# A change to a kernel

A Trainium2 kernel in raw Bass. Each change is traced through the code before it is run; then its result is given, and at the end why.

## The inputs

From the reference program:

~~~python
D_MODEL = 1024
BATCH = 1
SEQ = 256
DEPTH = 2
GRID_W = 64
N_Q_HEADS = 8
N_KV_HEADS = 2
HEAD_DIM = 64
Q_BLOCK = 128
ROPE_THETA = 10000.0
ATTN_WIDTH = N_Q_HEADS * HEAD_DIM
KV_WIDTH = N_KV_HEADS * HEAD_DIM
SGU_GROUPS = 8
SGU_WIDTH = 512
SGU_GROUP_DIM = SGU_WIDTH // SGU_GROUPS
SGU_CHUNK = 128
Q_END = ATTN_WIDTH
K_END = Q_END + KV_WIDTH
V_END = K_END + KV_WIDTH
Z_END = V_END + 2 * SGU_WIDTH
GA_END = Z_END + D_MODEL
IN_COLS = GA_END + D_MODEL
N_EXPERTS = 64
TOP_K = 8
N_GROUPS = 8
TOPK_GROUPS = 4
EXPERT_FF = 256
SHARED_FF = 256
ROUTED_SCALE = 2.5
MOE_BLOCK = 128
ALPHA = (2 * DEPTH) ** 0.25
BETA = (8 * DEPTH) ** -0.25
CTX_LEN = 256
N_MIXERS = 2
N_ATT = (DEPTH + 1) // 2
N_RWKV = DEPTH // 2
ATT_Q_HEADS = D_MODEL // HEAD_DIM
ATT_KV_HEADS = ATT_Q_HEADS // 4
ATT_GROUP = ATT_Q_HEADS // ATT_KV_HEADS
WINDOW = 128
BLOCK = 128
ROPE_BASE = 10000.0
RWKV_HEADS = D_MODEL // HEAD_DIM
DECAY_LORA = 64
ICLR_LORA = 64
GATE_LORA = 128
D_FF = 4 * D_MODEL
def setup_inputs(seed=0):
    out = dict(first_inputs(seed))
    for name, value in second_inputs(seed + 1).items():
        if name != "x":
            out[name + "_2"] = value
    return out
def setup_inputs(seed=0):
    import zlib
    import numpy as np
    out = dict(_drawn_inputs(seed))
    spreads = {}
    factors = {'q_scale': 8.0,
     'k_scale': 8.0,
     'sgu_ln_g': 8.0,
     'sgu_ln_b': 8.0,
     'b_spatial': 8.0,
     'w_branch_a': 2.785,
     'att_q_gain_2': 8.0,
     'att_k_gain_2': 8.0,
     'att_sink_2': 8.0,
     'rwkv_w1_2': 5.009,
     'rwkv_w2_2': 4.826,
     'rwkv_gn_g_2': 2.769,
     'rwkv_gn_b_2': 28.036}
    for name, (base, spread) in spreads.items():
        noise = np.random.default_rng([zlib.crc32(name.encode()), seed]).standard_normal(out[name].shape)
        drawn = base * np.exp(spread * noise) if base else spread * noise
        out[name] = jnp.asarray(drawn.astype(out[name].dtype))
    for name, factor in factors.items():
        out[name] = (out[name] * factor).astype(out[name].dtype)
    return out
~~~

## The kernel

This version passes the check below. Parts that the changes do not touch are left out, as marked.

~~~python
import math
from itertools import chain, groupby
from contextlib import ExitStack
import numpy as np
import concourse.bass as bass
from concourse import mybir
from concourse.alu_op_type import AluOpType as ALU
ACT = mybir.ActivationFunctionType
F32 = mybir.dt.float32
F32R = mybir.dt.float32r
AX = mybir.AxisListType.X
ALPHA = 4.0 ** 0.25
# ... lines 13 to 19 left out
FIRST = (16, 17, 18, 19)
# ... lines 21 to 37 left out
    def __init__(self):
        self.known, self.counting = {}, True
# ... lines 40 to 44 left out
    def __init__(self, sem, at):
        self.sem, self.at, self.n = sem, at, 0
    def __call__(self, key=None, by=1):
# ... lines 48 to 56 left out
    def __init__(self, tiles):
        self.tiles, self.of = tiles, {}
        self.restart()
    def restart(self):
        self.freed, self.turn, self.among = [() for _ in self.tiles], 0, range(8)
    def take(self, key, *freed):
        i = self.among[self.turn % len(self.among)]
        self.turn += 1
        return self.hold(i, key, *freed)
    def hold(self, i, key, *freed):
        old, self.freed[i], self.of[key] = self.freed[i], freed, self.tiles[i]
        return self.tiles[i], old
class Slots:
    def __init__(self, tiles, places, landed):
        self.places, self.tiles, self.landed, self.of, self.at = places, tiles, landed, {}, {}
        self.restart()
    def restart(self):
        self.used, self.turn, self.size = [() for _ in self.tiles], 0, NRING
    def take(self, key, used):
        i = self.turn % self.size
        self.turn = i + 1
        old, self.used[i], self.of[key], self.at[key] = self.used[i], used, self.tiles[i], self.places[i]
        return i, self.tiles[i], old
# ... lines 80 to 89 left out
    def __init__(self, e, done):
        self.e, self.done = e, done
    def act(self, out, in_, func, key=None, bias=0.0, scale=1.0, accum=None):
        more = {} if accum is None else {"accum_out": accum}
        self.e.wait_ge(*self.done.now())
        self.e.activation(out, in_, func, bias=bias, scale=scale, **more).then_inc(*self.done(key))
    def cp(self, out, in_, key=None):
        self.act(out, in_, ACT.Copy, key)
    def fma(self, out, in_, scale, bias, key=None):
        self.act(out, in_, ACT.Identity, key, bias=bias, scale=scale)
class VectorSteps:
    def __init__(self, e, done):
        self.e, self.done = e, done
    def tt(self, out, a, b, op, key=None):
        self.e.wait_ge(*self.done.now())
        self.e.tensor_tensor(out, a, b, op).then_inc(*self.done(key))
    def stt(self, out, a, s, b, op0, op1, key=None):
        self.e.wait_ge(*self.done.now())
        self.e.scalar_tensor_tensor(out, a, s, b, op0, op1).then_inc(*self.done(key))
    def ts(self, out, a, s1, s2, op0, op1, key=None):
        more = (s1, None, op0) if op1 is None else (s1, s2, op0, op1)
        self.e.wait_ge(*self.done.now())
        self.e.tensor_scalar(out, a, *more).then_inc(*self.done(key))
    def fma(self, out, in_, scale, bias, key=None):
        self.ts(out, in_, scale, bias, ALU.mult, ALU.add, key)
    def red(self, out, a, op, key=None):
        self.e.wait_ge(*self.done.now())
        self.e.tensor_reduce(out, a, AX, op).then_inc(*self.done(key))
    def rcp(self, out, a, key=None):
        self.e.wait_ge(*self.done.now())
        self.e.reciprocal(out, a).then_inc(*self.done(key))
    def cp(self, out, a, key=None):
        self.e.wait_ge(*self.done.now())
        self.e.tensor_copy(out, a).then_inc(*self.done(key))
    def ms(self, out, value, key=None):
        self.e.wait_ge(*self.done.now())
        self.e.memset(out, value).then_inc(*self.done(key))
    def top8(self, out, a, key=None):
        self.e.wait_ge(*self.done.now())
        self.e.max(out, a).then_inc(*self.done(key))
    def drop8(self, out, vals, a, imm, key=None):
        self.e.wait_ge(*self.done.now())
        self.e.match_replace(out, vals, a, imm).then_inc(*self.done(key))
    def bns(self, out, a, key=None):
        self.e.wait_ge(*self.done.now())
        self.e.bn_stats(out, a).then_inc(*self.done(key))
    def bna(self, out, a, key=None):
        self.e.wait_ge(*self.done.now())
        self.e.bn_aggr(out, a).then_inc(*self.done(key))
    def scan(self, out, a, b, key=None):
        self.e.wait_ge(*self.done.now())
        self.e.tensor_tensor_scan(out, a, b, 0.0, ALU.mult, ALU.add).then_inc(*self.done(key))
def bc(a, dim, n):
    dims = [list(d) for d in a.ap]
    dims.insert(dim, [0, n])
    return bass.AP(a.tensor, a.offset, dims)
def f32(a):
    return a.bitcast(F32)
def group(pe, out, pairs, start=True, stop=True):
    ins = None
    for i, (a, b) in enumerate(pairs):
        ins = pe.matmul(out, a, b, start=start and i == 0, stop=stop and i == len(pairs) - 1)
    return ins
def program(nc, D, out):
    ctx = ExitStack()
    with ctx:
        def sb(name, n):
            return ctx.enter_context(nc.sbuf_tensor(name, [128, n], F32))
        at = Values()
        signals, reached = [], {}
        def signal(name):
            signals.append(Signal(ctx.enter_context(nc.semaphore(name)), at))
# ... lines 162 to 166 left out
        ident = sb("ident", 128)
# ... lines 168 to 182 left out
        psum = Banks([ctx.enter_context(nc.psum_tensor(f"ps{i}", [128, 512], F32)) for i in range(8)])
# ... lines 184 to 187 left out
        made = signal("pe_made")
# ... lines 189 to 198 left out
        VO = D["voff"]
# ... lines 200 to 209 left out
        def keep_warm(pe, b, n):
            for _ in range(n):
                pe.matmul(b[:, 0:256], ident[:, :], condr[:, 0:256], start=True, stop=True)
# ... lines 213 to 219 left out
        def load(sp, key, used, src, parts=None, also=()):
# ... lines 221 to 228 left out
        def freed(pe, old):
            for key in old:
                reach(pe, *at[key])
        def reach(pe, sem, n):
            if reached.get(sem, 0) < n:
                pe.wait_ge(sem, n)
                reached[sem] = n
        VECTORS = [(0, v) for v in range(6)] + [(1, v) for v in range(6)]
        FROM = (2, 8, 12)
        partial = [arena[:, ARENA - (NAHEAD + 1) * 2048 + i * 1024:ARENA - (NAHEAD + 1) * 2048 + i * 1024 + 1024] for i in range(2)]
        def pieces_at(l, i):
            first = 4 * FROM[l] + 2 * i
# ... lines 241 to 273 left out
        def mods_dve(dve, do, u):
            l, v = VECTORS[u]
            dve.wait_ge(*at["mod sums", u])
            if v in (2, 5):
                dve.wait_ge(*at["gate bias", l, v])
# ... lines 279 to 333 left out
        def later_mods_dve(dve, do, i):
            for w in range(len(LATER)):
# ... lines 336 to 340 left out
                if TURNS_AT[w] == i:
                    l, v = LATER[w]
                    view = psum.of["later turned", w][:, 0:256].rearrange("p (c j s r) -> p j c s r", c=2, j=4, s=2)[:, :, :, :, 0]
                    bias = vecs[:, VO[f"b2_{l}"] + v * 8:VO[f"b2_{l}"] + v * 8 + 8].rearrange("p (j c) -> p j c", c=2)
# ... lines 345 to 348 left out
        class Pump:
            def __init__(self, opens, closes=None):
                self.opens, self.closes, self.open, self.next = opens, closes, None, 0
# ... lines 352 to 410 left out
        def turned_pe(pe, l, which, ready):
            xk = XS[:, :].rearrange("p (t d k) -> p t k d", t=2, k=8)
            for k2 in range(4):
                _, old = psum.take(("turned", l, which, k2), ("turned out", l, which, 2 * k2 + 1))
# ... lines 415 to 425 left out
        def turned_out(eng, do, mine, dst, l, which):
            o = l * 32 + which * 16
            for k in range(8):
                if k // 2 % 2 != mine:
                    continue
                if k % 2 == 0:
                    eng.wait_ge(*at["turned", l, which, k // 2])
                do.fma(dst[:, k * 256:k * 256 + 256], psum.of["turned", l, which, k // 2][:, k % 2 * 256:k % 2 * 256 + 256],
                       mod1[:, o + 8 + k:o + 9 + k], mod1[:, o + k:o + k + 1], ("turned out", l, which, k))
        def turned_done(eng, l, which):
            eng.wait_ge(*at["turned out", l, which, 5])
            eng.wait_ge(*at["turned out", l, which, 7])
# ... lines 438 to 469 left out
                do.tt(s_, s_, t_, ALU.add)
        def rope_act(act, do, key, nt, nh):
            ss = small[:, 64:64 + nt * nh].rearrange("p (t h) -> p t h", t=nt)
# ... lines 473 to 643 stand in the diff
        def end(name, which, done):
            if at.counting:
                at.known["end", name, which] = done.now()
        class MixerMemory:
            def __init__(self):
                (self.hT, self.PQ, self.PQt, self.Z, self.GS, self.qT, self.kT, self.oaT, self.obT, self.yT,
                 self.PP, self.PT, self.gain, self.tabs, self.sg, self.sbv, self.lg, self.lb, self.ws, self.TM) = carve(
# ... lines 651 to 662 left out
                self.oav = self.oaT.rearrange("p (a t) -> p a t", a=4)
# ... lines 664 to 666 left out
        M = MixerMemory()
        def mixer_heads(l):
            return Heads(("mixer", l), [1] * 8,
# ... lines 670 to 676 stand in the diff
                ended(pool, before, "act", "dve", "pe")
            pool.dma_start(rw, D["router_w"][l]).then_inc(*tables["router"](None, 16))
            pool.dma_start(rb, D["router_b"][l].partition_broadcast(128)).then_inc(*tables["router"](("router", l), 16))
            for dst, src in ((M.gain, D["qk_gain"][l].partition_broadcast(128)), (M.tabs, D["rope1"]),
# ... lines 681 to 684 left out
                pool.dma_start(dst, src).then_inc(*tables["mixer"](("mixer", l), 16) if dst is M.ws else tables["mixer"](None, 16))
        def gate_bias(pool, l, v):
            if l:
                ended(pool, ("mixer" if v == 2 else "moe", 0), "dve")
            pool.dma_start(gate[v // 3], D["b_gate"][l][(v // 3) * 1024:(v // 3) * 1024 + 1024].partition_broadcast(128)) \
                .then_inc(*tables[f"gate_bias_{v}"](("gate bias", l, v), 16))
# ... lines 691 to 708 left out
        def mixer_pe(pe, pump, l):
# ... lines 710 to 761 left out
            for gg in range(2):
# ... lines 763 to 768 left out
                ins.then_inc(*made(("sgu", l, gg)))
            reach(pe, *at["gated", l])
            for a in range(2):
                b, old = psum.take(("obT", l, a), ("obT out", l, a))
                freed(pe, old)
                for s in range(2):
                    for t in range(2):
                        ins = pe.transpose(b[:, s * 256 + t * 128:s * 256 + t * 128 + 128],
# ... lines 777 to 783 stand in the diff
                wa = weights.of["w_ba", l, hf].rearrange("p (c n) -> p c n", c=4)
                wb = weights.of["w_bb", l, hf].rearrange("p (c n) -> p c n", c=4)
# ... lines 786 to 831 left out
        def mixer_dve(dve, pump, l):
# ... lines 833 to 859 left out
            dve.wait_ge(*at["mixer", l])
# ... lines 861 to 882 left out
            for gg in range(2):
                bs = vec(f"b_sp{l}")[:, 4 * gg:4 * gg + 4]
                tmp = M.TM[:, 512 + gg * 512:1024 + gg * 512].rearrange("p (t g d) -> p t g d", t=2, g=4)
                dve.wait_ge(*at["sgu", l, gg])
# ... lines 887 to 899 left out
            dve.wait_ge(*at["mixer", l])
# ... lines 901 to 915 left out
        class ExpertMemory:
            def __init__(self):
# ... lines 918 to 939 left out
        ACC = 4
        def over(eng, done, l, block):
            chosen = eng.value_load(flags[0:1, l * 32:l * 32 + 1], min_val=0, max_val=1)
            n, before, always = done.n, list(psum.freed), dict(reached)
# ... lines 944 to 948 left out
            with eng.Else():
                if n:
                    eng.wait_ge(done.sem, n)
                eng.sem_inc(done.sem, done.n - n)
# ... lines 953 to 965 left out
        def moe_pool(pool, l):
            ended(pool, ("mixer", l), "pe", "act", "dve")
            pool.dma_start(E.order, D["order"]).then_inc(*tables["order"](("order", l), 16))
            pool.dma_start(E.lg, D["ln2_g"][l].partition_broadcast(128)).then_inc(*tables["moe"](None, 16))
            pool.dma_start(E.lb, D["ln2_b"][l].partition_broadcast(128)).then_inc(*tables["moe"](("moe", l), 16))
        def expert_rows(eng, name, l, e, first=FIRST):
# ... lines 972 to 995 left out
        def moe_pe(pe, l):
# ... lines 997 to 1070 left out
            def places():
# ... lines 1072 to 1079 left out
            for p, new, Q, ks in rounds(l):
# ... lines 1081 to 1090 left out
                else:
                    _, old = psum.hold(1, ("st", l, 0), ("st out", l, 0))
# ... lines 1093 to 1254 left out
        def moe_dve(dve, l):
# ... lines 1256 to 1267 left out
            sums = E.HX[:, 0:512].rearrange("p (g d c) -> p g d c", g=16, d=4)
# ... lines 1269 to 1301 left out
            seats = gt[:, 208:216].rearrange("p (t e) -> p t e", t=2)
# ... lines 1303 to 1320 left out
            mine = mk.rearrange("p (t e) -> p t e", t=2)[:, :, FIRST[0]:FIRST[0] + len(FIRST)]
# ... lines 1322 to 1408 left out
        def norm_pe(pe, key, s, sq, *waits):
# ... lines 1410 to 1412 left out
            group(pe, b[:, 0:256], [(ones[:, :], sq[:, k, :]) for k in range(8)]).then_inc(*made((key, "squares", s)))
# ... lines 1414 to 1420 left out
        def norm_root(act, do, key, s, R):
            act.wait_ge(*at[key, "squares", s])
            do.act(R, psum.of[key, "squares", s][:, 0:256], ACT.Sqrt, (key, "root", s), bias=eps6[:, 0:1],
                   scale=1.0 / 1024)
# ... lines 1425 to 1479 left out
        def normed(eng, key, s):
            eng.wait_ge(*at[key, "normed", s, 6])
            eng.wait_ge(*at[key, "normed", s, 7])
# ... lines 1483 to 1487 left out
        class MlpMemory:
            def __init__(self, nseg):
                self.W = W = nseg * 256
                hT, h1, *self.sq = carve(0, 8 * W, 32 * W, *[2048] * nseg)
                *self.Rs, self.AB = carve(8 * W + 32 * W + 2048 * nseg, *[256] * nseg, 16)
                self.hT, self.sq = hT.rearrange("p (k t) -> p k t", k=8), [a.rearrange("p (k t) -> p k t", k=8) for a in self.sq]
                self.h1 = h1.rearrange("p (s k t) -> p k s t", s=nseg, k=32)
                self.last = range(nseg - 1, -1, -1)
# ... lines 1496 to 1558 left out
        def mlp_dve(dve, pump, l, nseg, before):
# ... lines 1560 to 1582 left out
                if s:
                    context_dve(dve, do)
# ... lines 1585 to 1591 stand in the diff
            def __init__(self):
                (self.hT, self.PQ, self.tm, self.qT, self.kT, self.PP, self.PT, self.gain, self.tabs, own, self.mask, self.sk,
                 self.R, self.AB, self.TM) = carve(
                    0, 4096, 6144, 5120, 4096, 2048, 4096, 1024, 128, 256, 512, 512, 16, 256, 16, 2048, end=ARENA - 4096)
                self.oT, = carve(ARENA - 4096, 4096)
                self.sq = [v8(self.PP[:, s * 2048:s * 2048 + 2048]) for s in range(2)]
                self.xT = self.qT[:, 0:2048]
                self.hv = v8(self.hT)
                self.PQv = self.PQ.rearrange("p (t n) -> p t n", t=4)
                self.q4 = self.PQv[:, :, 0:1280].rearrange("p t (h d) -> p t h d", h=20)
                self.t4 = self.tm.rearrange("p (t h d) -> p t h d", t=4, h=20)
                self.tb = self.tabs.rearrange("p (c t d) -> p c t d", c=2, t=2)
                self.own = own.rearrange("p (m c t d) -> p m c t d", m=2, c=2, t=2)
                self.qv = v8(self.qT)
                self.kv = self.kT.rearrange("p (a t) -> p a t", a=4)
                self.ov = v8(self.oT)
                self.mk = self.mask.rearrange("p (t n) -> p t n", t=2)
            def dst_of(self, s, k):
                return self.hv[:, k, s * 256:s * 256 + 256]
        B = AttentionMemory()
        def b_heads():
            return Heads("att", [1] * 16 + [2] * 16,
                         lambda h, t: B.qv[64 * (h % 2):64 * (h % 2) + 64, h % 16 // 2,
# ... lines 1615 to 1623 stand in the diff
            pool.dma_start(B.tabs, D["rope2"]).then_inc(*tables["attention"](None, 16))
            pool.dma_start(B.mask, D["mask"]).then_inc(*tables["attention"](None, 16))
            pool.dma_start(B.sk, D["sink"].partition_broadcast(128)).then_inc(*tables["attention"]("attention", 16))
# ... lines 1627 to 1643 left out
        def turning_pe(pe, s, src, warm=0):
# ... lines 1645 to 1657 left out
        def attention_pe(pe, pump):
# ... lines 1659 to 1691 left out
            def projected(mt, s, *done):
                w = weights.of["w_o", mt // 2].rearrange("p (k c) -> p k c", k=8)
                reach(pe, *at["w_o", mt // 2])
                b, old = psum.take(("attended", mt, s), ("attention added", mt, *done))
                freed(pe, old)
# ... lines 1697 to 1712 stand in the diff
        def attention_act(act):
            do = ScalarSteps(act, acted)
            act.wait_ge(*at["sum out", 1, 3])
# ... lines 1716 to 1718 left out
            norm_act(act, do, "qkv", 0, 0, 1, B.sq[1], B.R, B.AB, B.dst_of)
# ... lines 1720 to 1724 left out
            for i, t in BLOCKS:
# ... lines 1726 to 1730 left out
                if i != 5:
                    act.wait_ge(*at["head sums", i, t])
# ... lines 1733 to 1739 left out
        def attention_dve(dve, pump):
# ... lines 1741 to 1744 left out
            for k2 in (0, 2):
                dve.wait_ge(*at["columns", 0, k2])
                do.cp(B.xT[:, k2 * 512:k2 * 512 + 512], psum.of["columns", 0, k2][:, :], ("columns out", 0, k2))
            dve.wait_ge(*at["columns out", 0, 3])
            do.cp(XS[:, :], B.xT, "x turned")
            norm_dve(dve, do, "qkv", 0, 0, 0, B.sq[0], B.R, B.AB, B.dst_of)
            def halves(v):
                n = len(v.shape) - 1
# ... lines 1753 to 1758 stand in the diff
                for n in range(2):
                    for t in range(2):
                        do.tt(halves(B.own[:, m, 1, t])[n], halves(B.tb[:, 1, t])[n], halves(g)[1 - n], ALU.mult)
            for i, t in BLOCKS:
# ... lines 1763 to 1777 left out
                do.rcp(ss, ss)
                do.tt(x, x, bc(ss, 2, 64), ALU.mult, ("roped 2", i, t) if i < 4 else None)
                if i == 4:
                    do.cp(B.TM[:, t * 512:t * 512 + 512].rearrange("p (g r d) -> p g r d", g=4, r=2), bc(x, 2, 2),
                          ("roped 2", 4, t))
# ... lines 1783 to 1791 stand in the diff
                           ("attention added", mt, "context"))
            attend_dve(dve, pump, b_heads(), context_added)
# ... lines 1794 to 1797 left out
        class ScanMemory:
            def __init__(self):
# ... lines 1800 to 1825 left out
        class ScanBuffers:
            def __init__(self, d):
                (AR, BK, C, Ep, pc, GB, GK, GL0, GL1, Xn, Xt, Y, BN, KN, VN) = carve(
                    R.base + d * 9240, 1024, 1024, 512, 520, 16, 1024, 1024, *[512] * 8)
                self.AR, self.BK, self.GB, self.GK = (
                    a.rearrange("p (a e t) -> p a e t", a=8, e=2) for a in (AR, BK, GB, GK))
                self.GL = [v8(GL0), v8(GL1)]
                self.Xn, self.Xt, self.Y, self.C = (v8(a) for a in (Xn, Xt, Y, C))
                self.BKN, self.VU = [v8(BN), v8(KN)], [v8(VN), self.C]
                self.T, self.U1 = self.GL[0], self.Xn
                self.Ep = v8(Ep)
                self.after, self.until = (self.Ep[:, :, d:d + 64], self.Ep[:, :, 1 - d:65 - d])
                self.pc = [pc[:, i * 8:i * 8 + 8] for i in range(2)]
                c0 = d * 512
                self.mG = R.cs[:, c0:c0 + 128].rearrange("p (e t) -> p e t", e=2)
                self.level = [R.cs[:, c0 + 128 + 64 * i:c0 + 192 + 64 * i] for i in range(6)]
                self.I = R.cs[:, 1024:1088]
# ... lines 1843 to 1853 left out
        def between(beside, second, n):
            for i, _ in enumerate(beside):
                if i == n:
                    next(second)
                yield
# ... lines 1859 to 1895 left out
        def features_pe(pe, s):
# ... lines 1897 to 1899 left out
            def lora(name, src, m, n, low, nd):
# ... lines 1901 to 1905 left out
                group(pe, b[0:n, 0:256], [(w[:, k, :], src[:, k, :]) for k in range(8)]).then_inc(*made(("low " + name, s)))
# ... lines 1907 to 1933 left out
            ins.then_inc(*made(("kk sums", s)))
# ... lines 1935 to 1937 left out
            if s == 0:
                for d in range(2):
# ... lines 1940 to 1944 left out
                    group(pe, b[:, 0:256], [(w[:, k, :], R.xg[:, k, :]) for k in range(8)]).then_inc(*made(("gate low", d)))
# ... lines 1946 to 1961 left out
        def spread_pe(pe, key, rows, ready, warm=0):
            for j in range(4):
                _, old = psum.take((key, "spread", j), (key, "spread out", j))
# ... lines 1965 to 1973 left out
        def spread_dve(dve, do, key, dst, done=None):
# ... lines 1975 to 2090 left out
        def in_turn(s, first, second, beside=()):
            beside, late = iter(beside), 2 * s
# ... lines 2093 to 2105 left out
        def steps(s, d):
            order = list(chunks(d))
# ... lines 2108 to 2303 left out
            def out(dst, key):
                act.wait_ge(*at[key])
                do.cp(dst, bank(key), (key[0] + " out", *key[1:]))
# ... lines 2307 to 2766 left out
        at.counting = False
# ... lines 2768 to 2781 left out
    K, N = w.shape[0] // 128, w.shape[1]
# ... lines 2783 to 2789 left out
def layout(I):
    I = {k: np.asarray(v) for k, v in I.items()}
# ... lines 2792 to 2849 left out
    order = np.zeros((128, 353), np.float32)
    later = sorted(range(len(FIRST), 64), key=lambda e: (-CAPS[e], e))
    order[:, list(range(len(FIRST))) + later] = np.arange(64)
    bias = 63.0 - np.arange(64)
    bias[list(FIRST)] = 2.0 ** 20 * (len(FIRST) - np.arange(len(FIRST)))
# ... lines 2855 to 2871 left out
    first = cols_i(I["ada_w_2"][0])[0:20]
    rest = [I["ada_w_2"][l].reshape(128, 4, 2, 6, 1024).transpose(3, 1, 0, 2, 4).reshape(24, 128, 2048) for l in range(2)]
# ... lines 2874 to 2901 left out
    one = p[:, None] // 64 == np.arange(32)[None, :] % 2
    two = p[:, None] % 32 == p[None, :] // 64
# ... lines 2904 to 2914 left out
    parts.append(np.tile(np.eye(64, dtype=np.float32), (2, 1)))
# ... lines 2916 to 2931 left out
~~~

## The check

Each version is built for the chip and then run in the instruction-level simulator with its race detector on. The run must end, and the outputs must be finite and agree with the reference within bounds. A version can fail by a data race, a semaphore race, a deadlock, NaN or inf, wrong values, a read of memory that it has not written, or a refusal by the build. The simulator fills memory that was never written with NaN and refuses most reads of bytes that still belong to an earlier tile.

## Change 1, to the kernel above

~~~diff
--- before.py
+++ after.py
@@ -473,171 +473,188 @@
             act.wait_ge(*at["rms sum", key])
             do.act(ss, ss, ACT.Sqrt, ("rms root", key), bias=eps6[:, 0:1], scale=1.0 / 64)
         class Heads:
-            def __init__(self, name, spans, q, k, v, PP, PT, O, out, mask=None, sinks=None, warm=lambda h: 0):
-                self.name, self.spans, self.q, self.k, self.v, self.PT, self.out = name, spans, q, k, v, PT, out
-                self.mask, self.sinks, self.warm, self.n = mask, sinks, warm, len(spans)
+            def __init__(self, name, spans, q, k, v, PP, PT, RR, out, mask=None, sinks=None):
+                self.name, self.spans, self.q, self.k, self.v, self.out = name, spans, q, k, v, out
+                self.mask, self.sinks, self.n = mask, sinks, len(spans) // 2
                 w = 256 * max(spans)
                 self.P = [PP[:, i * w:i * w + w] for i in range(8)]
-                self.O = O.rearrange("p (g t n) -> p g t n", g=self.n // 8, t=2)
+                self.PT = [[[p[:, (g * 2 + x) * 512:(g * 2 + x) * 512 + 512] for x in range(2)] for g in range(max(spans))]
+                           for p in PT]
+                self.RR = [RR[:, i * 512:i * 512 + 512] for i in range(2)]
                 self.top, self.low, self.sums, self.rest = (small[:, o:o + 64] for o in (200, 264, 328, 392))
             def weights_of(self, h, t):
                 return self.P[(2 * h + t) % 8][:, 0:256 * self.spans[h]]
-            def sink(self, G):
-                o = 8 * (G % 2)
-                return bc(self.sinks[:, o:o + 8], 2, 2)
-            def order(self):
-                late, back = [], []
-                def used(h, g):
-                    yield "values", h, g
-                    if h % 8 == 7 and g == self.spans[h] - 1:
-                        yield "group", h // 8, 0
-                        back.append(h // 8)
-                def finish(h):
-                    for g in range(self.spans[h]):
-                        yield "turn", h, g
-                        late.append((h, g))
-                        if len(late) > 1:
-                            yield from used(*late.pop(0))
-                for h in range(self.n):
-                    yield "scores", h, 0
-                    yield "pump", h, 0
-                    if h % 8 == 7 and self.sinks is not None:
-                        yield "sinks", h // 8, 0
-                    if h > 1:
-                        yield from finish(h - 2)
-                    if back and h % 8 > 2:
-                        yield "back", back.pop(0), 0
-                yield from finish(self.n - 2)
-                yield from finish(self.n - 1)
-                yield from used(*late.pop(0))
-                for G in back:
-                    yield "back", G, 0
-            def buffer(self, h, g):
-                n = sum(self.spans[:h]) + g
-                places = [(hh, gg) for hh in range(self.n) for gg in range(self.spans[hh])]
-                return n % 2, places[n - 2] if n > 1 else None
+            def span(self, i):
+                return self.spans[2 * i] if 0 <= i < self.n else 0
+            def seats(self, i):
+                if self.span(i) == 1:
+                    return [(2 * i + x) % 3 for x in range(2)]
+                return range(4)
+            def others(self, i):
+                return (3, 4, 5) if self.span(min(i, self.n - 1)) == 1 else (4, 5)
+            def scores_of(self, h, t):
+                key = self.name, "s", h, 1 if self.spans[h] == 1 else t
+                b = psum.of[key]
+                return b[:, t * 256:t * 256 + 256] if self.spans[h] == 1 else b[:, :]
         def attend_pe(pe, pump, H, between=None):
             name = H.name
-            psum.among = range(6)
-            for what, h, g in H.order():
-                if what == "scores":
-                    nk = 256 * H.spans[h]
+            for i in range(H.n + 2):
+                psum.among = H.others(i)
+                if i < H.n:
+                    seats = H.seats(i)
+                    for x in range(2):
+                        for t in range(2):
+                            h = 2 * i + x
+                            if H.span(i) == 2:
+                                _, old = psum.hold(seats[2 * t + x], (name, "s", h, t), (name, "p", h, t))
+                                freed(pe, old)
+                            elif t:
+                                _, old = psum.hold(seats[x], (name, "s", h, 1), (name, "p", h, 1))
+                                freed(pe, old)
+                    masked = H.mask is not None and H.span(i) == 2
                     for t in range(2):
-                        b, old = psum.take((name, "s", h, t), (name, "p", h, t))
-                        freed(pe, old)
-                        if t == 0:
-                            keep_warm(pe, b, H.warm(h))
-                        masked = H.mask is not None and H.spans[h] > 1
-                        ins = pe.matmul(b[:, 0:nk], H.q(h, t), H.k(h), start=True, stop=not masked)
-                        if masked:
-                            o = 128 - 128 * t
-                            ins = pe.matmul(b[:, o:o + 128], ident[:, :], H.mask[:, t, o:o + 128], start=False, stop=True)
-                        ins.then_inc(*made((name, "s", h, t)))
-                elif what == "pump":
+                        for h in (2 * i, 2 * i + 1):
+                            ins = pe.matmul(H.scores_of(h, t), H.q(h, t), H.k(h), start=True, stop=not masked)
+                            if t and not masked:
+                                ins.then_inc(*made((name, "s", h, 1)))
+                    if masked:
+                        for h in (2 * i, 2 * i + 1):
+                            for t in range(2):
+                                o = 128 - 128 * t
+                                pe.matmul(H.scores_of(h, t)[:, o:o + 128], ident[:, :], H.mask[:, t, o:o + 128], start=False,
+                                          stop=True).then_inc(*made((name, "s", h, t)))
                     pump()
                     if between:
-                        between(h)
-                elif what == "turn":
-                    b, old = psum.take((name, "turned", h, g), (name, "turned out", h, g))
+                        between(i, 0)
+                for g in range(max(H.span(i - 1), H.span(i - 2))):
+                    if g < H.span(i - 1):
+                        for h in (2 * i - 2, 2 * i - 1):
+                            b, old = psum.take((name, "turned", h, g), (name, "turned out", h, g))
+                            freed(pe, old)
+                            reach(pe, *at[name, "p", h, 1])
+                            for c in range(2):
+                                for t in range(2):
+                                    o, kc = c * 256 + t * 128, (2 * g + c) * 128
+                                    ins = pe.transpose(b[:, o:o + 128], H.weights_of(h, t)[:, kc:kc + 128], ident[:, :])
+                            ins.then_inc(*made((name, "turned", h, g)))
+                    if g < H.span(i - 2):
+                        j, x0 = (i - 2) // 2, (i - 2) % 2 * 256
+                        if g == 0 and i % 2 == 0:
+                            _, old = psum.hold(6 + j % 2, (name, "o", j), (name, "o out", j))
+                            freed(pe, old)
+                        for h in (2 * i - 4, 2 * i - 3):
+                            reach(pe, *at[name, "turned out", h, g])
+                        for c in range(2):
+                            for x in range(2):
+                                h = 2 * i - 4 + x
+                                ins = pe.matmul(psum.of[name, "o", j][64 * x:64 * x + 64, x0:x0 + 256], H.v(h, 2 * g + c),
+                                                H.PT[i % 2][g][x][:, c * 256:c * 256 + 256], start=g == 0 and c == 0,
+                                                stop=g == H.span(i - 2) - 1 and c == 1)
+                        ins.then_inc(*made((name, "values", i - 2, g)))
+                if i > 1 and i % 2 == 0:
+                    j = i // 2 - 1
+                    b, old = psum.take((name, "shares", j), (name, "shares out", j))
                     freed(pe, old)
-                    reach(pe, *at[name, "p", h, 1])
-                    for c in range(2):
+                    reach(pe, *at[name, "inverse", j])
+                    for p in range(2):
                         for t in range(2):
-                            o, kc = c * 256 + t * 128, (2 * g + c) * 128
-                            ins = pe.transpose(b[:, o:o + 128], H.weights_of(h, t)[:, kc:kc + 128], ident[:, :])
-                    ins.then_inc(*made((name, "turned", h, g)))
-                elif what == "values":
-                    if h % 8 == 0 and g == 0:
-                        for t in range(2):
-                            _, old = psum.hold(6 + t, (name, "o", h // 8, t), (name, "o out", h // 8, t))
-                            freed(pe, old)
-                    ti = H.buffer(h, g)[0]
-                    reach(pe, *at[name, "turned out", h, g])
-                    for t in range(2):
-                        for c in range(2):
-                            o = ti * 512 + c * 256 + t * 128
-                            ins = pe.matmul(psum.of[name, "o", h // 8, t][:, h % 8 * 64:h % 8 * 64 + 64],
-                                            H.PT[:, o:o + 128], H.v(h, 2 * g + c), start=g == 0 and c == 0,
-                                            stop=g == H.spans[h] - 1 and c == 1)
-                    ins.then_inc(*made((name, "values", h, g)))
-                elif what == "back":
-                    for i in range(2):
-                        b, old = psum.take((name, "back", h, i), (name, "back out", h, i))
-                        freed(pe, old)
-                        for t in range(2):
-                            reach(pe, *at[name, "o out", h, t])
-                        for a in range(2):
-                            for t in range(2):
-                                o = (2 * i + a) * 128
-                                ins = pe.transpose(b[:, a * 256 + t * 128:a * 256 + t * 128 + 128],
-                                                   H.O[:, h, t, o:o + 128], ident[:, :])
-                        ins.then_inc(*made((name, "back", h, i)))
+                            for x in range(2):
+                                o = 8 * j + 4 * p + 2 * x + t
+                                by = H.sums[:, o:o + 1]
+                                by = bass.AP(by.tensor, by.offset, [list(by.ap[0]), [0, 64]])
+                                ins = pe.matmul(b[64 * x:64 * x + 64, p * 256 + t * 128:p * 256 + t * 128 + 128], by, ident[:, :],
+                                                start=True, stop=True)
+                    ins.then_inc(*made((name, "shares", j)))
+                if i < H.n:
+                    pump()
+                    if between:
+                        between(i, 1)
             psum.among = range(8)
-        def attend_out(eng, do, mine, H, what, h, g):
-            name = H.name
-            if what == "turn":
-                ti, before = H.buffer(h, g)
-                if ti == mine:
-                    if before:
-                        eng.wait_ge(*at[name, "values", *before])
-                    eng.wait_ge(*at[name, "turned", h, g])
-                    do.cp(H.PT[:, ti * 512:ti * 512 + 512], psum.of[name, "turned", h, g][:, 0:512],
-                          (name, "turned out", h, g))
-            if what == "back":
-                eng.wait_ge(*at[name, "back", h, mine])
-                do.cp(H.out(h)[:, 2 * mine:2 * mine + 2, :],
-                      psum.of[name, "back", h, mine][:, :].rearrange("p (a t) -> p a t", a=2), (name, "back out", h, mine))
         def attend_dve(dve, pump, H, between=None):
             do, name = VectorSteps(dve, formed), H.name
-            for what, h, g in H.order():
-                two = slice(2 * h, 2 * h + 2)
-                all_ = slice(16 * h, 16 * h + 16)
-                if what == "scores":
+            def turned_copy(h, g):
+                if h // 2 > 1:
+                    dve.wait_ge(*at[name, "values", h // 2 - 2, H.span(h // 2 - 2) - 1])
+                dve.wait_ge(*at[name, "turned", h, g])
+                do.cp(H.PT[h // 2 % 2][g][h % 2], psum.of[name, "turned", h, g][:, 0:512], (name, "turned out", h, g))
+            for i in range(H.n + 2):
+                for x in range(2):
+                    h = 2 * i + x
+                    two = slice(2 * h, 2 * h + 2)
+                    if i < H.n:
+                        if H.span(i) == 1:
+                            dve.wait_ge(*at[name, "s", h, 1])
+                            do.red(H.top[:, two], psum.of[name, "s", h, 1][:, :].rearrange("p (t k) -> p t k", t=2), ALU.max)
+                        else:
+                            for t in range(2):
+                                dve.wait_ge(*at[name, "s", h, t])
+                                do.red(H.top[:, 2 * h + t:2 * h + t + 1], H.scores_of(h, t), ALU.max)
+                        if H.sinks is None:
+                            do.ts(H.low[:, two], H.top[:, two], -0.125, None, ALU.mult, None, (name, "max", h))
+                        else:
+                            do.ts(H.low[:, two], H.top[:, two], -0.125, H.sinks[:, h % 16:h % 16 + 1], ALU.mult, ALU.min,
+                                  (name, "max", h))
+                        if x == 0:
+                            pump()
+                            if between:
+                                between(i, 0)
+                    if x < H.span(i - 1):
+                        turned_copy(2 * i - 2, x)
+                if H.sinks is not None and i % 2 and i < H.n:
+                    j = i // 2
+                    f = slice(8 * j, 8 * j + 8)
+                    do.tt(H.rest[:, f].rearrange("p (a t) -> p a t", t=2), H.low[:, f].rearrange("p (a t) -> p a t", t=2),
+                          bc(H.sinks[:, 4 * j % 16:4 * j % 16 + 4], 2, 2), ALU.subtract, (name, "rest", j))
+                if i > 1 and i % 2 == 0:
+                    j = i // 2 - 1
+                    f = slice(8 * j, 8 * j + 8)
+                    dve.wait_ge(*at[name, "p", 2 * i - 1, 1])
+                    if H.sinks is not None:
+                        dve.wait_ge(*at[name, "rest exp", j])
+                        do.tt(H.sums[:, f], H.sums[:, f], H.rest[:, f], ALU.add)
+                    do.rcp(H.sums[:, f], H.sums[:, f], (name, "inverse", j))
+                if i > 2 and i % 2:
+                    j = (i - 3) // 2
+                    dve.wait_ge(*at[name, "shares out", j])
+                    dve.wait_ge(*at[name, "values", i - 2, H.span(i - 2) - 1])
+                    do.tt(H.out(j), psum.of[name, "o", j][:, :].rearrange("p (a t) -> p a t", a=2),
+                          H.RR[j % 2].rearrange("p (a t) -> p a t", a=2), ALU.mult, (name, "o out", j))
+                if i < H.n:
+                    pump()
                     if between:
-                        between(h)
-                    for t in range(2):
-                        dve.wait_ge(*at[name, "s", h, t])
-                        do.red(H.top[:, 2 * h + t:2 * h + t + 1], psum.of[name, "s", h, t][:, 0:256 * H.spans[h]], ALU.max)
-                    if H.sinks is None:
-                        do.ts(H.low[:, two], H.top[:, two], -0.125, None, ALU.mult, None, (name, "max", h))
-                    else:
-                        i = h % 16
-                        do.ts(H.low[:, two], H.top[:, two], 0.125, H.sinks[:, i:i + 1], ALU.mult, ALU.max)
-                        do.ts(H.low[:, two], H.low[:, two], -1.0, None, ALU.mult, None, (name, "max", h))
-                elif what == "sinks":
-                    do.tt(H.rest[:, all_].rearrange("p (a t) -> p a t", t=2), H.sink(h),
-                          H.low[:, all_].rearrange("p (a t) -> p a t", t=2), ALU.add, (name, "rest", h))
-                elif what == "pump":
-                    pump()
-                elif what == "group":
-                    dve.wait_ge(*at[name, "p", 8 * h + 7, 1])
-                    if H.sinks is not None:
-                        dve.wait_ge(*at[name, "rest exp", h])
-                        do.tt(H.sums[:, all_], H.sums[:, all_], H.rest[:, all_], ALU.add)
-                    do.rcp(H.sums[:, all_], H.sums[:, all_])
-                    by = H.sums[:, all_].rearrange("p (a t) -> p a t", t=2)
-                    dve.wait_ge(*at[name, "values", 8 * h + 7, H.spans[8 * h + 7] - 1])
-                    for t in range(2):
-                        do.tt(H.O[:, h, t, :].rearrange("p (a v) -> p a v", a=8),
-                              psum.of[name, "o", h, t][:, :].rearrange("p (a v) -> p a v", a=8), bc(by[:, :, t], 2, 64),
-                              ALU.mult, (name, "o out", h, t))
-                attend_out(dve, do, 0, H, what, h, g)
+                        between(i, 1)
         def attend_act(act, H):
             do, name = ScalarSteps(act, acted), H.name
-            for what, h, g in H.order():
-                if what == "scores":
-                    act.wait_ge(*at[name, "max", h])
-                    if h > 3:
-                        act.wait_ge(*at[name, "turned", h - 4, H.spans[h - 4] - 1])
+            for i in range(H.n + 2):
+                for x in range(2):
+                    h = 2 * i + x
                     for t in range(2):
-                        i = 2 * h + t
-                        do.act(H.weights_of(h, t), psum.of[name, "s", h, t][:, 0:256 * H.spans[h]], ACT.Exp,
-                               (name, "p", h, t), bias=H.low[:, i:i + 1], scale=0.125, accum=H.sums[:, i:i + 1])
-                elif what == "sinks":
-                    all_ = slice(16 * h, 16 * h + 16)
-                    act.wait_ge(*at[name, "rest", h])
-                    do.act(H.rest[:, all_], H.rest[:, all_], ACT.Exp, (name, "rest exp", h))
-                attend_out(act, do, 1, H, what, h, g)
+                        if i < H.n:
+                            if t == 0:
+                                act.wait_ge(*at[name, "max", h])
+                                if i > 1:
+                                    act.wait_ge(*at[name, "turned", h - 4, H.span(i - 2) - 1])
+                            n = 2 * h + t
+                            do.act(H.weights_of(h, t), H.scores_of(h, t), ACT.Exp, (name, "p", h, t), bias=H.low[:, n:n + 1],
+                                   scale=0.125, accum=H.sums[:, n:n + 1])
+                        if t == 0 and x < H.span(i - 1):
+                            hh = 2 * i - 1
+                            if i > 2:
+                                act.wait_ge(*at[name, "values", i - 3, H.span(i - 3) - 1])
+                            act.wait_ge(*at[name, "turned", hh, x])
+                            do.cp(H.PT[(i - 1) % 2][x][1], psum.of[name, "turned", hh, x][:, 0:512],
+                                  (name, "turned out", hh, x))
+                if H.sinks is not None and i % 2 and i < H.n:
+                    j = i // 2
+                    f = slice(8 * j, 8 * j + 8)
+                    act.wait_ge(*at[name, "rest", j])
+                    do.act(H.rest[:, f], H.rest[:, f], ACT.Exp, (name, "rest exp", j))
+                if i > 1 and i % 2 == 0:
+                    j = i // 2 - 1
+                    if j > 1:
+                        act.wait_ge(*at[name, "o out", j - 2])
+                    act.wait_ge(*at[name, "shares", j])
+                    do.cp(H.RR[j % 2], psum.of[name, "shares", j][:, :], (name, "shares out", j))
         def ended(eng, name, *others):
             for other in others:
                 eng.wait_ge(*at["end", name, other])
@@ -670,7 +687,7 @@
                          lambda h, t: M.qv[64 * (h % 2):64 * (h % 2) + 64, h // 2, t * 128:t * 128 + 128],
                          lambda h: M.kv[64 * (h % 2):64 * (h % 2) + 64, h // 4, :],
                          lambda h, c: M.PQv[:, c, 640 + 64 * (h // 4):704 + 64 * (h // 4)],
-                         M.PP, M.PT, M.PQt[:, 0:1024], lambda G: M.oav)
+                         M.PP, (M.PT, M.TM[:, 512:1536]), M.PQt[:, 0:1024], lambda j: M.oav[:, 2 * j:2 * j + 2, :])
         def mixer_pool(pool, l):
             before = ("moe", l - 1) if l else None
             if before:
@@ -777,7 +794,7 @@
                                            M.Zv[:, t, (2 * a + s) * 128:(2 * a + s) * 128 + 128], ident[:, :])
                 ins.then_inc(*made(("obT", l, a)))
             for i in range(2):
-                reach(pe, *at[("mixer", l), "back out", 0, i])
+                reach(pe, *at[("mixer", l), "o out", i])
             for a in range(2):
                 reach(pe, *at["obT out", l, a])
             for hf in range(2):
@@ -1585,7 +1602,7 @@
             end(("mlp", l), "dve", formed)
         def v8(a):
             return a.rearrange("p (k t) -> p k t", k=8)
-        OUT_AT = range(20, 28)
+        OUT_AT = [(i, x) for i in range(10, 14) for x in range(2)]
         class AttentionMemory:
             def first(self, h):
                 return 1 - h // 16
@@ -1615,9 +1632,8 @@
                                            B.first(h) * 256 + t * 128:B.first(h) * 256 + t * 128 + 128],
                          lambda h: B.kv[64 * (h % 2):64 * (h % 2) + 64, h % 16 // 4, B.first(h) * 256:512],
                          lambda h, c: B.PQv[:, B.first(h) * 2 + c, 1280 + 64 * (h % 16 // 4):1344 + 64 * (h % 16 // 4)],
-                         B.PP, B.PT, B.tm[:, 0:4096],
-                         lambda G: B.ov[:, G % 2 * 4:G % 2 * 4 + 4, B.first(8 * G) * 256:B.first(8 * G) * 256 + 256], B.mk, B.sk,
-                         lambda h: 0 if h in OUT_AT else 1)
+                         B.PP, (B.tm[:, 0:2048], B.tm[:, 2048:4096]), B.PT,
+                         lambda j: B.ov[:, j % 4 * 2:j % 4 * 2 + 2, B.first(4 * j) * 256:B.first(4 * j) * 256 + 256], B.mk, B.sk)
         def attention_pool(pool):
             ended(pool, ("moe", 1), "pe")
             pool.dma_start(B.gain, D["gain2"].partition_broadcast(128)).then_inc(*tables["attention"](None, 16))
@@ -1697,16 +1713,14 @@
                 c = mt % 2 * 128
                 group(pe, b[:, 0:256], [(w[:, k, c:c + 128], B.ov[:, k, s * 256:s * 256 + 256]) for k in range(8)]) \
                     .then_inc(*made(("attended", mt, s)))
-            def context_out(h):
-                if h in OUT_AT:
-                    for G in range(2):
-                        for i in range(2):
-                            reach(pe, *at["att", "back out", G, i])
-                    projected(h - OUT_AT[0], 1, "context")
+            def context_out(i, x):
+                if (i, x) in OUT_AT:
+                    for j in range(4):
+                        reach(pe, *at["att", "o out", j])
+                    projected(OUT_AT.index((i, x)), 1, "context")
             attend_pe(pe, pump, b_heads(), context_out)
-            for G in range(4):
-                for i in range(2):
-                    reach(pe, *at["att", "back out", G, i])
+            for j in range(4, 8):
+                reach(pe, *at["att", "o out", j])
             for mt in range(8):
                 projected(mt, 0)
             end("attention", "pe", made)
@@ -1753,6 +1767,7 @@
                 w_ = v.rearrange("p h (g e j) -> p h g e j", g=2, e=2) if n == 2 else v.rearrange("p (g e j) -> p g e j", g=2, e=2)
                 return (w_[:, :, :, 0, :], w_[:, :, :, 1, :]) if n == 2 else (w_[:, :, 0, :], w_[:, :, 1, :])
             dve.wait_ge(*at["attention"])
+            do.ts(B.sk, B.sk, -1.0, None, ALU.mult, None)
             for m in range(2):
                 g = B.gain[:, 64 * m:64 * m + 64]
                 do.tt(B.own[:, m, 0], B.tb[:, 0], bc(g, 1, 2), ALU.mult)
@@ -1783,9 +1798,9 @@
             for a in TURNS[0::2]:
                 dve.wait_ge(*at["qkT 2", a])
                 do.cp(B.qv[:, a, :] if a < 8 else B.kv[:, a - 8, :], psum.of["qkT 2", a][:, :], ("qkT 2 out", a))
-            def context_added(h):
-                mt = h - OUT_AT[0] - 1
-                if 0 <= mt < 8:
+            def context_added(i, x):
+                if (i, x) in OUT_AT:
+                    mt = OUT_AT.index((i, x))
                     x = X[1][:, mt, :]
                     dve.wait_ge(*at["attended", mt, 1])
                     do.stt(x, psum.of["attended", mt, 1][:, 0:256], mv2[:, 0, 2, mt, 1:2], x, ALU.mult, ALU.add,
~~~

### Trace

1. Hunks in order.
- `Heads.__init__`: `PT` becomes two buffer sets of 512-column pieces, `RR` two 512-column buffers; `O`, `warm`, `order` and `buffer` go.
- `seats`, `others`, `scores_of`: score banks 0-2 (span 1) or 0-3 (span 2), the rest 3-5 or 4-5.
- `attend_pe`: pairs of heads, values turned round (features on partitions), new "shares" matmuls from `small`, no "back" transposes.
- `attend_dve`: one maximum per bank for span 1, `min` with negated sinks, inverse per four heads, product straight into `H.out(j)`.
- `attend_act`: odd heads' turned copies and the copy to `RR`.
- `mixer_heads`: set 1 in `M.TM[:, 512:1536]`, `RR` in `M.PQt`.
- Mixer projection and `context_out`: wait on "o out"; `OUT_AT` becomes pairs.
- `b_heads`: sets in `B.tm`, `RR` in `B.PT`.
- `attention_dve`: `B.sk` negated once; `context_added` loses its lag of one.

2. Score banks. With span 1, `seats` gives i=0: 0,1; i=1: 2,0; i=2: 1,2. At i=1 head 3 takes bank 0, whose freed key is `(name, "p", 0, 1)`. ACT reads t=0 before t=1 and each step waits for `done.now()`, so both reads are covered. The two heads contract over partitions 0-63 and 64-127, which are different row tiles; do they meet in one bank? `seats[x]` separates them. At i=8, span 2, heads 16 and 17 hold banks 0,1 (t=0) and 2,3 (t=1); bank 3's last "turned" or pump key is waited for through `freed(pe, old)`. The mask matmul adds with `start=False` to columns 128:256 (t=0) or 0:128 (t=1) of the score in the same bank. No other start falls in that bank in between.

3. Does `start=True` for t=1 in a span-1 bank spoil t=0? It clears bits over the bank, not data, as the Trainium skill's PSUM page states, and t=0 is one finished matmul. DVE reads only after `(name, "s", h, 1)`, which follows both, since PE completes matmuls in order. ACT reads only after "max". No bank is read by two engines at once here.

4. Values. Output is partitions `64*x:64*x+64`, columns `x0:x0+256`. For pair 0, x0=0: c=0 starts each x's two quadrants, c=1 adds. Pair 1 starts at x0=256 one iteration later, when pair 0's sum is complete; clearing its bits is harmless. With span 2, g=0 and g=1 of pair i-2 finish within iteration i, so no open group is cut. Operands: `H.v` has 64 columns as stationary and `PT` 256 as moving, so the result is 64 by 256. Bank 6+j%2 is taken at even i=2j+2 and waits for "o out" j-2, which DVE makes at its iteration 2j-1. It closes.

5. Shares. Column `o = 8j+4p+2x+t` equals 2h+t for h=4j+2p+x. Stationary `by` repeats that column 64 times, moving is `ident`, so every row of the 64 by 128 result holds the inverse per token. Its place, p*256+t*128 on partitions 64x, agrees with the values layout (`c * 256 + t * 128` in the turned bank, so 256 columns in t order). `small` and `ident` are both engine-readable SBUF. The PE read waits for "inverse" j, whose DVE step waits for p of head 2i-1=4j+3 and, with sinks, "rest exp" j. The final multiply has one PSUM input and one SBUF input, which is legal for VectorE.

6. Sinks. `B.sk` becomes -s before any use. `low = min(-0.125*top, -s)` is minus the old maximum. `rest = low - (-s) = low + s`, as before. `4 * j % 16` gives heads 0,4,8,12 and repeats. The negation follows `dve.wait_ge(*at["attention"])`, so the DMA has landed, and it runs once.

7. Turned buffers. Pair i-1 uses set (i-1)%2; DVE writes x=0 and ACT x=1. Both wait for "values" i-3 once i>2. The `B.tm` offsets reach 3*512+512=2048 per set. For `P`, `(2h+t)%8` repeats after four heads and ACT waits for "turned" h-4, last g. At i=9, `span(8)=2` and `span(7)=1`: turned runs g=0,1, values g=0 only, and the wait names `H.span(...)-1`, which exists.

8. Deadlock with only banks 4,5? In PE iteration 11 the takes are projected(2), turned (20,0), (21,0), (20,1), (21,1), projected(3), beside any pump. Turned (20,0) may wait on "attention added" mt=1, which DVE made at the end of iteration 10. Turned (21,0) waits on mt=2, added by DVE `between(11, 0)` after max(22), whose scores PE already issued. Here the old lag of one would have put the release after DVE's own turned copies; the new `mt = OUT_AT.index((i, x))` removes it. Turned (20,1) waits on DVE's x=0 copy, (21,1) on ACT's copy after p(22,0). In an even iteration shares wait on a DVE x=1 copy and "inverse", whose p(2i-1) ACT made an iteration earlier. None needs a later PE instruction.

9. Pump takes rotate through the same two or three banks. Each engine's calls number two per pair, 32 or 8, as before, and DVE's first pump precedes its turned copy. The pump bodies are left out, so whether one leaves a bank open across calls cannot be tested.

10. Tail. With n=16, i=16 holds bank 7 for j=7 and makes shares 7; i=17 does values 15; DVE at i=17 makes "o out" 7. `context_out` at (10,0) needs "o out" 0-3, and j=3 is made at DVE i=9. The mixer has n=4: j=0,1 at i=3,5, matching `range(2)`.

11. Moved memory. `B.tm` was rope scratch. DVE ropes every block before `attend_dve`, and ACT's first write follows "turned", which needs p, which needs "max", so it comes after. In the mixer, `M.TM[:, 512:1536]` is also `tmp` of the gating loop on DVE. If that loop precedes attention, "max" orders ACT's write behind it; if it follows, DVE has already waited for all values. The call's place and other `TM` or `PQt` users are left out, but either sequence orders the printed accesses. `RR` reuse waits for "o out" j-2, and PE no longer reads that region.

12. No fault follows from the printed lines. The riskiest new access is the turned copy into `M.TM` beside the gating scratch, ordered by the "max" and "values" waits; next is the narrow bank rotation, closed by the in-step `context_added`. The residual doubt lies in the unseen pump bodies and scratch users. A pass is forecast.

Verdict before the run: it passes the check (chance of passing: 75 in 100).

### Result

The version passed the check. It also gave the right result on a Trainium2 chip.

## Why change 1 passed

A near version was refused by the build:

~~~text
AssertionError: matmul: the stationary operand (lhsT) lowers to [[512, 128], [2, 2], [0, 64]], which must be a [K, M] pattern with exactly one free dimension (got 3 dims including the partition dim); slice or rearrange lhsT so its free dims merge (the compiler back end: "RHS AP can only have one free dimension")
  line 2787, in program: block.tensor(tensor)
  line 2709, in tensor: mixer_pe(pe, pump, l)
  line 774, in mixer_pe: attend_pe(pe, pump, mixer_heads(l))
  line 564, in attend_pe: ins = pe.matmul(b[:, p * 256 + t * 128:p * 256 + t * 128 + 128], by, ident[:, :], start=True, stop=True)
~~~

From that version to this one:

~~~diff
--- before.py
+++ after.py
@@ -559,8 +559,10 @@
                     for p in range(2):
                         for t in range(2):
-                            o = 8 * j + 4 * p + t
-                            by = H.sums[:, o:o + 3]
-                            by = bass.AP(by.tensor, by.offset, [list(by.ap[0]), [2, 2], [0, 64]])
-                            ins = pe.matmul(b[:, p * 256 + t * 128:p * 256 + t * 128 + 128], by, ident[:, :], start=True, stop=True)
+                            for x in range(2):
+                                o = 8 * j + 4 * p + 2 * x + t
+                                by = H.sums[:, o:o + 1]
+                                by = bass.AP(by.tensor, by.offset, [list(by.ap[0]), [0, 64]])
+                                ins = pe.matmul(b[64 * x:64 * x + 64, p * 256 + t * 128:p * 256 + t * 128 + 128], by, ident[:, :],
+                                                start=True, stop=True)
                     ins.then_inc(*made((name, "shares", j)))
                 if i < H.n:
~~~

The shares matmul is where this version could most easily have broken. It feeds the PE a stationary operand read straight out of `small`, by a hand-built broadcast pattern. The line that keeps it legal is `by = bass.AP(by.tensor, by.offset, [list(by.ap[0]), [0, 64]])`: one partition dimension and one free dimension, a single column repeated 64 times.

The near version covered both heads of a pair in one matmul, with `[list(by.ap[0]), [2, 2], [0, 64]]`. The build refused it: lhsT "lowers to [[512, 128], [2, 2], [0, 64]]" and must have "exactly one free dimension". Steps 2 and 0 cannot merge into one dimension. The rule comes from the message.

The passing lines loop `for x in range(2)`, take `o = 8 * j + 4 * p + 2 * x + t`, and write each head's 64 rows to `b[64 * x:64 * x + 64, ...]`. Those are the same columns and the same result as the refused form, in two instructions. Each is a finished start-and-stop matmul on its own rows and columns, so no open sum is cut. The values for `by` are ready because `reach(pe, *at[name, "inverse", j])` stands before the loops.

The trace in hindsight. The forecast was right. Step 5 met the deciding operand: it computed the column 2h+t and the ordering correctly, but tested legality only as "engine-readable SBUF" and did not count the free dimensions of `by`. There is one, which is what the build demands.

Step 8 reaches the right conclusion for the printed takes. Its sentence "In an even iteration shares wait on a DVE x=1 copy" fails at i=8, where `H.span(7)` is 1: there the take two before the shares is turned (14,0), which DVE copies at x=0. That copy comes earlier still, so nothing is lost. The calls of `pump()` stand before the turned takes and after the shares take, so they do not shift this wait.

Steps 9 and 11 rested on left-out lines: the pump bodies, and the other users of `TM` and `PQt`. The pass settles both doubts for the simulator, and the chip run gave the right result.

To carry over: when a change builds a matmul's stationary operand by hand as a broadcast pattern, count its free dimensions after merging: without `perf_mode=DoubleRow`, the build takes exactly one beside the partition dimension.
